# A change to a kernel

A Trainium2 kernel in raw Bass for eight cores. Each change is traced through the code before it is run; then its result is given, and at the end why.

## The inputs

From the reference program:

~~~python
D_MODEL = 1024
BATCH = 32
SEQ = 256
DEPTH = 2
DEC_BATCH = 4
DEC_SEQ = 2048
PAST_LEN = 256
GRID_W = 64
POOL_WIDTH = D_MODEL // 4
POOL_GROUPS = 4
POOL_GROUP_DIM = POOL_WIDTH // POOL_GROUPS
POOL_WINDOWS = (2, 4, 8, 16)
HY_WIDTH = D_MODEL // 4
HY_ORDER = 2
HY_DIRS = 2
HY_BANDS = 16
HY_EMB = 1 + 2 * HY_BANDS
HY_FFN = 64
HY_SHORT = 3
HY_TARGET = 1e-2
HY_FAST = 0.3
HY_SLOW = 1.5
NA_HEAD_DIM = 64
NA_WIDTH = D_MODEL // 2
NA_HEADS = NA_WIDTH // NA_HEAD_DIM
NA_MAX_KH = 8
NA_KW = 16
MIX_WIDTH = POOL_WIDTH + HY_WIDTH + NA_WIDTH
IN_WIDTH = POOL_WIDTH + (HY_ORDER + 1) * HY_WIDTH + 3 * NA_WIDTH
D_FF = 4 * D_MODEL
N_MOD = 6
NORM_EPS = 1e-6
Q_BLOCK = 128
def setup_inputs(seed: int = 0) -> dict:
    key = jax.random.key(seed)
    ks = jax.random.split(key, 32)
    f32 = jnp.float32
    D = D_MODEL
    def nrm(k, shape, scale):
        return scale * jax.random.normal(k, shape, f32)
    return {
        "x_prompt": nrm(ks[0], (BATCH, SEQ, D), 1.0),
        "x_sample": nrm(ks[1], (DEC_BATCH, DEC_SEQ, D), 1.0),
        "cache_k": nrm(ks[2], (DEC_BATCH, DEPTH, PAST_LEN, NA_HEADS, NA_HEAD_DIM), 1.0),
        "cache_v": nrm(ks[3], (DEC_BATCH, DEPTH, PAST_LEN, NA_HEADS, NA_HEAD_DIM), 1.0),
        "c": nrm(ks[4], (DEC_BATCH, D), 1.0),
        "c_ctx": nrm(ks[5], (D,), 1.0),
        "norm1_g": 1.0 + nrm(ks[6], (DEPTH, D), 0.02),
        "norm2_g": 1.0 + nrm(ks[7], (DEPTH, D), 0.02),
        "w_mod": nrm(ks[8], (DEPTH, D, N_MOD * D), 0.5 * D ** -0.5),
        "b_mod": nrm(ks[9], (DEPTH, N_MOD * D), 0.01),
        "w_in": nrm(ks[10], (DEPTH, D, IN_WIDTH), D ** -0.5),
        "pool_w": nrm(ks[11], (DEPTH, POOL_GROUPS, POOL_GROUP_DIM, POOL_GROUP_DIM), POOL_GROUP_DIM ** -0.5),
        "pool_scale": 1.0 + nrm(ks[12], (DEPTH, POOL_WIDTH), 0.1),
        "hy_conv_w": nrm(ks[13], (DEPTH, HY_SHORT, (HY_ORDER + 1) * HY_WIDTH), HY_SHORT ** -0.5),
        "hy_conv_b": nrm(ks[14], (DEPTH, (HY_ORDER + 1) * HY_WIDTH), 0.01),
        "hy_f1_w": nrm(ks[15], (DEPTH, HY_EMB, HY_FFN), 2.0 * HY_EMB ** -0.5),
        "hy_f1_b": nrm(ks[16], (DEPTH, HY_FFN), 0.1),
        "hy_f1_freq": 1.0 + nrm(ks[17], (DEPTH, HY_FFN), 0.1),
        "hy_f2_w": nrm(ks[18], (DEPTH, HY_FFN, HY_FFN), 2.0 * HY_FFN ** -0.5),
        "hy_f2_b": nrm(ks[19], (DEPTH, HY_FFN), 0.1),
        "hy_f2_freq": 1.0 + nrm(ks[20], (DEPTH, HY_FFN), 0.1),
        "hy_f3_w": nrm(ks[21], (DEPTH, HY_FFN, HY_DIRS * HY_ORDER * HY_WIDTH), HY_FFN ** -0.5),
        "hy_bias": nrm(ks[22], (DEPTH, HY_ORDER, HY_WIDTH), 0.1),
        "q_norm_g": 1.0 + nrm(ks[23], (DEPTH, NA_HEAD_DIM), 0.02),
        "k_norm_g": 1.0 + nrm(ks[24], (DEPTH, NA_HEAD_DIM), 0.02),
        "rel_bias": nrm(ks[25], (DEPTH, NA_HEADS, 2 * NA_MAX_KH - 1, 2 * NA_KW - 1), 0.1),
        "w_out": nrm(ks[26], (DEPTH, MIX_WIDTH, D), MIX_WIDTH ** -0.5),
        "w_up": nrm(ks[27], (DEPTH, D, D_FF), D ** -0.5),
        "w_down": nrm(ks[28], (DEPTH, D_FF, D), D_FF ** -0.5),
    }
~~~

## The kernel

This version passes the check below. Parts that the changes do not touch are left out, as marked.

~~~python
import numpy as np
import ml_dtypes
import concourse.bass as bass
import concourse.mybir as mybir
from concourse.bass_utils import run_bass_kernel_spmd
F32 = mybir.dt.float32
BF16 = mybir.dt.bfloat16
ALU = mybir.AluOpType
AF = mybir.ActivationFunctionType
AX = mybir.AxisListType
NPBF = ml_dtypes.bfloat16
D = 1024
NT = 2048
# ... lines 14 to 23 left out
PL = 94
# ... lines 25 to 30 left out
class Arena:
# ... lines 32 to 34 left out
        self.persist = self.BASE
# ... lines 36 to 53 left out
    def s(self, name, shape, dt):
        t = self._alloc(name, shape, dt, self.cur)
        self.cur += self._bytes(shape, dt)
        assert self.cur <= self.TOP, f"SBUF overflow at {name}: {self.cur}"
        return t
    def reset(self, to=None):
        self.cur = self.persist if to is None else to
    def at(self, name, shape, dt, off):
        return self._alloc(name, shape, dt, off)
    def mark(self):
        return self.cur
# ... lines 65 to 79 left out
        self.base = 0
    def at(self, n):
        return self.base + n
def build_nc():
    nc = bass.Bass("TRN2", target_bir_lowering=False)
    def din(name, shape, dt=F32):
        return nc.dram_tensor(name, list(shape), dt, kind="ExternalInput").ap()
# ... lines 87 to 95 left out
    f3_w = din("f3_w", [2, 64, 1024])
    small = din("small", [128, NV])
    sfilt_d = din("sfilt", [128, 4])
    gqk = din("gqk", [2, 128, 1024])
    gcol = din("gcol", [2, 128, 2])
    cachek = din("cachek", [2, 256, 512])
# ... lines 102 to 106 left out
    bias_d = din("biasbank", [2, 8, 128, 60 * 64], BF16)
# ... lines 108 to 116 left out
    v_out = nc.dram_tensor("vout", [2, NT, 512], F32, kind="ExternalOutput").ap()
    khat = nc.dram_tensor("khat", [2, 2, 8, 128, 1024], F32, kind="Internal").ap()
    pe, act, dve, pool, sp = nc.tensor, nc.scalar, nc.vector, nc.gpsimd, nc.sync
    A = Arena(nc)
# ... lines 121 to 125 left out
    BANKS = [psG[:, 0:512], psG[:, 512:1024], psO[:, :], psS0[:, 0:512], psS0[:, 512:1024],
# ... lines 127 to 145 left out
    def sig(name):
        if name not in sigs:
            sigs[name] = Sig(nc, name)
        return sigs[name]
    def closes(**counts):
        for name, n in counts.items():
            sigs[name].base += n
# ... lines 153 to 166 left out
    sp.dma_start(out=smallt[:, :], in_=small).then_inc(const_ld.h, 16)
    sp.dma_start(out=sfilt[:, :], in_=sfilt_d).then_inc(const_ld.h, 16)
    sp.dma_start(out=identb[:, :], in_=identb_d).then_inc(const_ld.h, 16)
    sp.dma_start(out=identf[:, :], in_=identf_d).then_inc(const_ld.h, 16)
    sp.dma_start(out=onesm[:, :], in_=onesm_d).then_inc(const_ld.h, 16)
# ... lines 172 to 177 left out
    wn_ld = sig("wn_ld")
    def pool_prefetch(kind, l, hh=0, parts=(0, 1, 2)):
        if kind == "pool":
            pool.dma_start(out=WN[:, :, 0:256], in_=wsrc(w_in[l], 0, D, 0, 256)).then_inc(wn_ld.h, 16)
            return 1
        if kind == "attn":
            for part in parts:
                c0 = 1024 + part * 512 + hh * 256
                pool.dma_start(out=WN[:, :, part * 256:(part + 1) * 256],
                               in_=wsrc(w_in[l], 0, D, c0, c0 + 256)).then_inc(wn_ld.h, 16)
            return len(parts)
        pool.dma_start(out=WN[:, :, :], in_=wsrc(w_in[l], 0, D, 256, 1024)).then_inc(wn_ld.h, 16)
        return 1
    ada_mm = sig("ada_mm")
    pm = BANKS[6]
    def pe_ada(wmt, j0, ncols, silu_c):
# ... lines 194 to 197 left out
        m.then_inc(ada_mm.h, 1)
    NADA = 6
    def prologue():
# ... lines 201 to 214 left out
        rstd, tmpn = norm_scratch(A.mark())
        wm = [A.s(f"wm{i}", [128, 8, 512], BF16) for i in range(2)]
        rnf_off = A.mark()
# ... lines 218 to 221 left out
        kst = [A.s(f"kst{i}", [128, 2, 512], F32) for i in range(2)]
# ... lines 223 to 229 stand in the diff
        fb = A.s("fb", [128, 2], F32)
        SB = [BANKS[0], BANKS[1]]
        EB, OB = BANKS[0], BANKS[1]
        KB = [BANKS[4], BANKS[5]]
# ... lines 234 to 237 left out
        flt_ld, w3_ld, wnt_ld, dec_ld = sig("flt_ld"), sig("w3_ld"), sig("wnt_ld"), sig("dec_ld")
# ... lines 239 to 245 stand in the diff
            sig("fb_done"), sig("kd_mm"), sig("kd_ev"), sig("abs_done"), sig("kn_mm"))
        rnf_done, rn_done, u_done, ad_done, ad_sub = (
            sig("rnf_done"), sig("rn_done"), sig("u_done"), sig("ad_done"), sig("ad_sub"))
# ... lines 249 to 257 stand in the diff
                sp.dma_start(out=w1[:, l * 64:(l + 1) * 64], in_=f1_w[l]).then_inc(flt_ld.h, 16)
            sp.wait_ge(w2_zero.h, w2_zero.at(1))
# ... lines 260 to 294 left out
        def pool_prog():
            def slab(sl):
                if sl >= 2:
                    pool.wait_ge(ada_mm.h, ada_mm.at(sl - 1))
                pool.dma_start(out=wm[sl % 2][:, :, :],
# ... lines 300 to 306 stand in the diff
                slab(sl)
# ... lines 308 to 320 left out
            return n_wn
        def pe_prog():
            def ada(sl):
                if sl == 0:
                    pe.wait_ge(silu_done.h, silu_done.at(1))
                pe.wait_ge(wm_ld[sl % 2].h, wm_ld[sl % 2].at(16 * (sl // 2 + 1)))
                pe_ada(wm[sl % 2], sl * 4, 4, silu_c)
            def taps(l, t):
# ... lines 329 to 340 stand in the diff
                    pe.wait_ge(wnt_ld.h, wnt_ld.at(16))
# ... lines 342 to 344 left out
                for cb in range(2):
                    m = pe.matmul(NB[cb], lhsT=wn[:, t, :], rhs=absk[g % 2][:, cb * 512:(cb + 1) * 512],
# ... lines 347 to 417 left out
        def act_prog():
# ... lines 419 to 434 left out
            def filters(n):
# ... lines 436 to 438 left out
                act.copy(out=ke[:, :], in_=EB).then_inc(ke_ev.h, 1)
                act.wait_ge(ko_mm.h, ko_mm.at(n + 1))
                act.copy(out=ko[:, :], in_=OB).then_inc(ko_ev.h, 1)
# ... lines 442 to 444 left out
            for n in range(16):
# ... lines 446 to 449 left out
                elif n == 8:
                    scale(1)
            for n in range(16, 32):
                filters(n)
                if n in (18, 20, 22, 24):
# ... lines 455 to 457 left out
                    act_squares(b, range(0, 8, 2))
# ... lines 459 to 461 left out
                if n in (24, 26, 28, 30):
                    for k in range(8):
# ... lines 464 to 469 stand in the diff
            for li in range(2):
# ... lines 471 to 554 left out
        n_wn = pool_prog()
# ... lines 556 to 558 left out
        closes(wm_ld0=16 * NADA // 2, wm_ld1=16 * NADA // 2, x_tr=32, x_ev0=16, x_ev1=16, flt_ld=80, w3_ld=32, wnt_ld=16, dec_ld=16, ada_mm=NADA, wn_ld=16 * n_wn)
        norm_closes(4)
        stage_barrier()
    def ada_rest(l, j0, j1):
        dve.tensor_tensor(out=modv[:, l, j0:j1], in0=pm[:, j0:j1], in1=sm(l * PL + C_BMOD + j0, j1 - j0),
                          op=ALU.add).then_inc(mod_sum.h, 1)
        mod_sum.base += 1
    def ada_scale(l, which):
        cg, cs = ((C_N1G, 8), (C_N2G, 32))[which]
        dve.wait_ge(mod_sum.h, mod_sum.base)
# ... lines 569 to 574 left out
    def norm_scratch(where=None):
        o = A.mark() if where is None else where
        rstd = [A.at(f"rstd{i}", [128, 512], F32, o + 2048 * i) for i in range(2)]
        tmpn = [A.at(f"tmpn{i}", [128, 512], F32, o + 4096 + 2048 * i) for i in range(2)]
# ... lines 579 to 587 stand in the diff
        bs = slice(b * 512, (b + 1) * 512)
        for k in ks:
# ... lines 590 to 619 left out
        closes(sqa_done=4, sqd_done=n_sqd, ssq_mm=4, ln_done=4, rstd_done=4, xs_done=32, hn_done=32)
    wo_ld, wo_mm, x_upd = sig("wo_ld"), sig("wo_mm"), sig("x_upd")
    def wout_load(l, wo, rows):
        for n, row0 in enumerate(rows):
            pool.dma_start(out=wo[:, 2 * n:2 * n + 2, :],
                           in_=wsrc(w_out[l], row0, row0 + 256, 0, D)).then_inc(wo_ld.h, 16)
        wo_ld.base += 16 * len(rows)
    def pe_wout(ys, wo):
        pe.wait_ge(wo_ld.h, wo_ld.base)
        for n in range(32):
            dc, b = n // 4, n % 4
            if n >= 4:
                pe.wait_ge(x_upd.h, x_upd.at(n - 3))
            for kc in range(4):
                m = pe.matmul(BANKS[n % 4], lhsT=wo[:, kc, dc * 128:(dc + 1) * 128],
                              rhs=ys[kc // 2][:, kc % 2, b * 512:(b + 1) * 512], start=(kc == 0), stop=(kc == 3))
            m.then_inc(wo_mm.h, 1)
    def dve_wout(l, gate_col):
        for n in range(32):
            dc, b = n // 4, n % 4
            bs = slice(b * 512, (b + 1) * 512)
            dve.wait_ge(wo_mm.h, wo_mm.at(n + 1))
# ... lines 642 to 647 stand in the diff
        ypT = A.s("ypT", [128, 2, NT], BF16)
        apool = A.s("apool", [128, 4, 3, 4, 128], BF16)
# ... lines 650 to 655 stand in the diff
        yp_mm, yp_ev = sig("yp_mm"), sig("yp_ev")
# ... lines 657 to 668 stand in the diff
            pe.wait_ge(wn_ld.h, wn_ld.base)
# ... lines 670 to 704 left out
        def act_prog():
            for i in range(0, 16, 2):
                act.wait_ge(up_mm.h, up_mm.at(i + 1))
                act.copy(out=upool[:, i, :], in_=BANKS[0][:, 0:256]).then_inc(up_ev0.h, 1)
# ... lines 709 to 713 left out
            for n in range(8):
                b, gp = n // 2, n % 2
                act.wait_ge(yp_mm.h, yp_mm.at(n + 1))
                act.activation(out=ypT[:, gp, b * 512:(b + 1) * 512], in_=BANKS[n % 4], func=AF.Identity,
                               scale=sm(lo + C_PSC + gp)).then_inc(yp_ev.h, 1)
# ... lines 719 to 729 left out
        n_wn = pool_prog()
        pe_prog()
        act_prog()
        dve_prog()
# ... lines 734 to 763 stand in the diff
        QKB = [BANKS[3], BANKS[4], BANKS[5]]
        VB = [BANKS[0], BANKS[1]]
        QTB, KTB = psT[:, 0:256], psO[:, :].bitcast(BF16)[:, 0:256]
        def bc64(t, first, n, width):
            a_ = t[:, :]
            return bass.AP(tensor=a_.tensor, offset=a_.offset + first, ap=[[width, 128], [1, n], [0, 64]])
        ebt_ld = [sig(f"ebt_ld{i}") for i in range(4)]
        gk_ld, gt_ld, kc_ld, vc_ld = sig("gk_ld"), sig("gt_ld"), sig("kc_ld"), sig("vc_ld")
        kc_tr, kct_done, qk_mm, v_mm = sig("kc_tr"), sig("kct_done"), sig("qk_mm"), sig("v_mm")
        gprod_done, v_ev, va_done, ss_done, rs_done = (
            sig("gprod_done"), sig("v_ev"), sig("va_done"), sig("ss_done"), sig("rs_done"))
# ... lines 775 to 802 stand in the diff
            def half(q):
                c0 = 3072 + (hh * 6 + q) * 256
                if q >= 2:
                    pool.wait_ge(ada_mm.h, ada_mm.at(q - 1))
                pool.dma_start(out=wmh[q % 2][:, :, :],
                               in_=wsrc(w_mod[l], 0, D, c0, c0 + 256)).then_inc(wm_ld[q % 2].h, 16)
            for q in range(min(2, NHALF)):
                half(q)
            pool.wait_ge(gk_ld.h, gk_ld.at(16))
            for i in range(16):
                p2 = i % 2
                if i in (5, 7, 9, 11) and NHALF:
# ... lines 815 to 829 stand in the diff
                                         in_=kc_tok[:, t, c * 128:(c + 1) * 128], identity=identb[:, :])
                m.then_inc(kc_tr.h, 1)
            pe.wait_ge(wn_ld.h, wn_ld.base)
            def mm(i):
                ts_ = slice(i * 128, (i + 1) * 128)
                if i >= 3:
                    pe.wait_ge(knr_done.h, knr_done.at(i - 2))
                for k in range(8):
                    m = pe.matmul(QKB[i % 3], lhsT=hT[:, k, ts_], rhs=WN[:, k, 0:512], start=(k == 0),
                                  stop=(k == 7))
                m.then_inc(qk_mm.h, 1)
                if i >= 2:
                    pe.wait_ge(v_ev.h, v_ev.at(i - 1))
                for k in range(8):
                    m = pe.matmul(VB[i % 2][:, 0:256], lhsT=hT[:, k, ts_], rhs=WN[:, k, 512:768],
                                  start=(k == 0), stop=(k == 7))
# ... lines 846 to 854 stand in the diff
                                     identity=identb[:, :])
                m.then_inc(q_tr.h, 1)
                if i >= 1:
                    pe.wait_ge(kt_done.h, kt_done.at(i))
                for c in range(2):
                    m = pe.transpose(out=KTB[:, c * 128:(c + 1) * 128],
                                     in_=qkb[i % 3][:, 256 + c * 128:256 + (c + 1) * 128], identity=identb[:, :])
# ... lines 862 to 873 stand in the diff
                    pe_ada(wmh[q % 2], 24 + (hh * 6 + q) * 2, 2, silu_c)
            tr(15)
        def act_qkv():
            def cached():
                act.wait_ge(kc_tr.h, kc_tr.at(1))
                act.wait_ge(gt_ld.h, gt_ld.at(16))
                for t in range(2):
                    act.activation(out=KcT[:, :, t * 128:(t + 1) * 128],
                                   in_=psT[:, t * 256:(t + 1) * 256].rearrange("p (c k) -> p c k", c=2),
                                   func=AF.Identity, scale=gtmp[:, 0:1]).then_inc(kct_done.h, 1)
            def kt(i):
# ... lines 885 to 887 left out
                act.activation(out=KT[:, :, i * 128:(i + 1) * 128],
                               in_=KTB.rearrange("p (c t) -> p c t", c=2), func=AF.Identity,
                               scale=gprod[:, 0:1]).then_inc(kt_done.h, 1)
            for i in range(16):
                p2 = i % 2
                act.wait_ge(qk_mm.h, qk_mm.at(i + 1))
                if i >= 2:
# ... lines 895 to 908 stand in the diff
                act.activation(out=rs[p2][:, :], in_=ss[p2][:, :], func=AF.Ln, scale=1.0 / 64.0,
                               bias=eps_ap).then_inc(ln_ss.h, 1)
                act.wait_ge(ln_ss.h, ln_ss.at(i + 1))
                act.activation(out=rs[p2][:, :], in_=rs[p2][:, :], func=AF.Exp,
                               scale=-0.5).then_inc(rs_done.h, 1)
                hl, part = i // 4, i % 4
                if part == 0:
                    act.wait_ge(ebt_ld[hl].h, ebt_ld[hl].at(16))
                act.activation(out=ebt[hl][:, part * 960:(part + 1) * 960],
                               in_=ebt[hl][:, part * 960:(part + 1) * 960], func=AF.Exp).then_inc(eb_exp.h, 1)
            kt(14)
            kt(15)
        def dve_qkv():
            dve.memset(Vaug[:, :, :, 64:65], 1.0)
            dve.wait_ge(gt_ld.h, gt_ld.at(16))
            dve.tensor_tensor(out=gprod[:, :], in0=gtmp[:, 0:1], in1=gtmp[:, 1:2],
                              op=ALU.mult).then_inc(gprod_done.h, 1)
            def qt(i):
                dve.wait_ge(q_tr.h, q_tr.at(i + 1))
                dve.tensor_copy(out=QT[:, :, i * 128:(i + 1) * 128],
                                in_=QTB.rearrange("p (c t) -> p c t", c=2)).then_inc(qt_done.h, 1)
            for i in range(16):
                p2 = i % 2
# ... lines 932 to 941 left out
                dve.tensor_tensor(out=qkb[i % 3][:, :].rearrange("p (h c) -> p h c", h=8),
                                  in0=QKB[i % 3].rearrange("p (h c) -> p h c", h=8),
                                  in1=bc64(rs[p2], 0, 8, 8), op=ALU.mult).then_inc(qkb_done.h, 1)
                if i >= 2:
                    dve.wait_ge(kn_done.h, kn_done.at(i - 1))
                dve.tensor_tensor(out=knr[p2][:, :].rearrange("p (h c) -> p h c", h=4),
                                  in0=QKB[i % 3][:, 256:512].rearrange("p (h c) -> p h c", h=4),
                                  in1=bc64(rs[p2], 4, 4, 8), op=ALU.mult).then_inc(knr_done.h, 1)
            qt(14)
            qt(15)
            if NHALF:
                dve.wait_ge(ada_mm.h, ada_mm.at(NHALF))
                ada_rest(l, 24 + hh * 12, 36 + hh * 12)
                if hh == 1:
# ... lines 956 to 961 left out
        pe.wait_ge(vc_ld.h, vc_ld.at(16))
# ... lines 963 to 985 stand in the diff
        step_of = {kind_n: s for s, kind_n in enumerate(STEPS)}
        last_key = [keys_of(i)[-1] for i in range(16)]
        last_use = [key_rows(j)[1] // 2 - 1 for j in range(16)]
        def head(hl):
            return hl // 2, slice((hl % 2) * 64, (hl % 2 + 1) * 64)
        def values_at(s):
            if not LAG <= s < 80 + LAG:
# ... lines 993 to 1015 stand in the diff
                pe.wait_ge(bm_done.h, bm_done.at(hl * 16 + last_key[i] + 1))
                if i % 4 == 0:
                    pe.wait_ge(sc_exp.h, sc_exp.at(hl * 20 + step_of["ctx", i // 4] + 1))
                    if u >= 2:
                        pe.wait_ge(yt_done.h, yt_done.at(u - 1))
                out = psOs[u % 2][:, (i % 4) * 65:(i % 4 + 1) * 65]
                for n, j in enumerate(keys_of(i)):
                    c0 = PAD + 128 * i - 64 * key_rows(j)[0]
                    pe.matmul(out, lhsT=PT[(hl * 16 + j) % NPT][:, c0:c0 + 128], rhs=Vaug[:, j, hl, :],
                              start=(n == 0), stop=False)
                for t in range(2):
                    m = pe.matmul(out, lhsT=PTc[u % 3][:, t, (i % 4) * 128:(i % 4 + 1) * 128], rhs=Vc[:, t, hl, :],
                                  start=False, stop=(t == 1))
                m.then_inc(pv_mm.h, 1)
# ... lines 1030 to 1036 left out
        def act_core():
            for s in range(80):
                hl, (kind, j) = s // 20, STEPS[s % 20]
                act.wait_ge(sc_mm.h, sc_mm.at(s + 1))
# ... lines 1041 to 1046 left out
                else:
                    g = hl * 16 + j
                    n = (key_rows(j)[1] - key_rows(j)[0]) * 64
                    if g >= NPT:
                        g_ = g - NPT
                        act.wait_ge(pv_mm.h, pv_mm.at(g_ // 16 * 16 + last_use[g_ % 16] + 1))
                    act.activation(out=PT[g % NPT][:, PAD:PAD + n], in_=psS[s % 3][:, 0:n], func=AF.Exp,
                                   scale=0.125).then_inc(sc_exp.h, 1)
        def dve_core():
            for t in PT:
                dve.memset(t[:, 0:PAD], 0.0)
            def out(u):
                o = psOs[u % 2][:, 0:260].rearrange("p (i c) -> p i c", c=65)
                hl, i0 = u // 4, u % 4 * 4
                dve.wait_ge(pv_mm.h, pv_mm.at(u * 4 + 4))
                dve.reciprocal(out=rcp[u % 2][:, :].rearrange("p (i c) -> p i c", c=1),
                               in_=o[:, :, 64:65]).then_inc(rcp_done.h, 1)
                dve.wait_ge(rcp_done.h, rcp_done.at(u + 1))
                dve.tensor_tensor(out=ytok[:, i0:i0 + 4, hl * 64:(hl + 1) * 64], in0=o[:, :, 0:64],
                                  in1=bc64(rcp[u % 2], 0, 4, 4), op=ALU.mult).then_inc(yt_done.h, 1)
            for s in range(80 + LAG):
                if s < 80:
                    hl, (kind, j) = s // 20, STEPS[s % 20]
                    if kind == "key":
                        n = (key_rows(j)[1] - key_rows(j)[0]) * 64
                        p = PT[(hl * 16 + j) % NPT][:, PAD:PAD + n]
                        dve.wait_ge(sc_exp.h, sc_exp.at(s + 1))
                        dve.tensor_tensor(out=p, in0=p, in1=ebt[hl][:, bias_col(j):bias_col(j) + n],
                                          op=ALU.mult).then_inc(bm_done.h, 1)
# ... lines 1076 to 1085 stand in the diff
        y_tr, y_ev0, y_ev1 = sig("y_tr"), sig("y_ev0"), sig("y_ev1")
        YB = [psT[:, 0:512], psO[:, :].bitcast(BF16)[:, 0:512], BANKS[5].bitcast(BF16)[:, 0:512],
              BANKS[6].bitcast(BF16)[:, 0:512]]
        def y_place(g):
            return ynaT[:, :, g * 256:(g + 1) * 256].rearrange("p c (i t) -> p c i t", i=2)
        def y_bank(g):
            return YB[g % 4].rearrange("p (c i t) -> p c i t", c=2, i=2)
        def pe_out():
# ... lines 1094 to 1102 left out
            if hh == 0:
# ... lines 1104 to 1106 left out
        def act_out():
            for g in range(0, 8, 2):
                act.wait_ge(y_tr.h, y_tr.at(g + 1))
                act.copy(out=y_place(g), in_=y_bank(g)).then_inc(y_ev0.h, 1)
# ... lines 1111 to 1119 left out
        closes(y_tr=8, y_ev0=4, y_ev1=4)
# ... lines 1121 to 1124 left out
    def hyena_phase(l, ynaT):
        A.reset()
        A.s("kept", [128, 2, NT], BF16)
        lo = l * PL
# ... lines 1129 to 1134 left out
        sp.dma_start(out=tab[:, 0, :, :], in_=tab_d[0].rearrange("p (a m) -> p a m", a=8)).then_inc(tab_ld.h, 16)
        sp.dma_start(out=tab[:, 1, :, :], in_=tab_d[1].rearrange("p (a m) -> p a m", a=8)).then_inc(tab_ld.h, 16)
        mark = A.mark()
# ... lines 1138 to 1185 left out
        closes(hu_mm=24, hu_ev=48, cv_step=18, cv_done=6)
        stage_barrier()
        A.reset(mark)
        WN_OFF = HT_OFF + 32768
        wo = A.at("wo", [128, 4, D], BF16, WN_OFF)
# ... lines 1191 to 1220 left out
        def every_other(t, cc, t0_, n=512):
            a_ = t[:, cc, t0_:t0_ + 1]
# ... lines 1223 to 1330 left out
        def dve_fft():
# ... lines 1332 to 1338 left out
            for o in range(2):
# ... lines 1340 to 1344 left out
                for j in range(8):
# ... lines 1346 to 1359 left out
                    def twice(r):
                        a_ = k[:, :, r, :]
# ... lines 1362 to 1417 left out
        closes(z_tr=16, z_ev0=8, z_ev1=8, f_mm=16, od_ev=16, xpm_done=16, u_done=16, uv_done=16, y_done=16, pm_done=32,
               ie_mm=16, io_mm=32, gst_done=16, ze_new=8, zo_new=8)
# ... lines 1420 to 1427 left out
    def mlp_phase(l, ys, wo):
# ... lines 1429 to 1437 left out
        up_mm, relu_done, sq_done, dn_mm, xm_upd = (
# ... lines 1439 to 1451 left out
        def pool_prog():
            def load(n):
                fg, kind, hf = loads[n]
# ... lines 1455 to 1475 left out
            n_wn = 0
# ... lines 1477 to 1482 left out
            for fg in range(4):
# ... lines 1484 to 1500 left out
                if fg == 0 and l + 1 < 2:
                    n_wn = pool_prefetch("pool", l + 1) + pool_prefetch("attn", l + 1, 0, (1, 2))
            return n_wn
        def pe_prog():
# ... lines 1505 to 1531 left out
            for fg in range(4):
# ... lines 1533 to 1554 left out
                for n in range(32):
# ... lines 1556 to 1558 left out
                    if dc >= 4 and wts[1] is None:
                        wts[1] = tile(fg, "dn", 1)
                    if n >= 4:
                        pe.wait_ge(xm_upd.h, xm_upd.at(fg * 32 + n - 3))
# ... lines 1563 to 1571 left out
                        ssq(b - 1, 1)
            if l == 0:
# ... lines 1574 to 1581 stand in the diff
                    act.wait_ge(sq_done.h, sq_done.at(g - 1))
                act.activation(out=rl[g % 2][:, :], in_=BANKS[g % 4], func=AF.Relu).then_inc(relu_done.h, 1)
# ... lines 1584 to 1603 left out
                act_shift(l, 1, 3, g - 8, tmpn)
            for g in range(16, 128):
# ... lines 1606 to 1613 stand in the diff
                        act_shift(l + 1, 0, b - 1, k, tmpn)
            act_rstd(3, QB[1], rstd)
            for k in range(8):
                act_shift(l + 1, 0, 3, k, tmpn)
        def dve_prog():
            for n in range(32):
# ... lines 1620 to 1622 left out
                dve.scalar_tensor_tensor(out=xT[:, dc, bs], in0=BANKS[n % 4], scalar=modv[:, l, 16 + dc:17 + dc],
                                         in1=xT[:, dc, bs], op0=ALU.mult, op1=ALU.add).then_inc(x_upd.h, 1)
# ... lines 1625 to 1628 left out
        def dve_down():
            for fg in range(4):
                for n in range(32):
                    dc, b = place(fg, "dn", n)
                    if l == 0 and fg == 1 and n == 12:
                        dve.wait_ge(ada_mm.h, ada_mm.at(6))
# ... lines 1635 to 1649 left out
        n_wn = pool_prog()
# ... lines 1651 to 1658 left out
        closes(up_mm=128, relu_done=128, act_done=128, dn_mm=128, xm_upd=128, wn_ld=16 * n_wn, ada_mm=NSLAB,
               wo_mm=32, x_upd=32)
# ... lines 1661 to 1665 left out
    def store_y():
# ... lines 1667 to 1681 left out
        def act_prog():
            for i in range(NTILE):
# ... lines 1684 to 1686 left out
                act.copy(out=yst[i % 2][:, 0:512], in_=BANKS[0]).then_inc(yo_ev0.h, 1)
# ... lines 1688 to 1702 left out
        dve_prog()
# ... lines 1704 to 1712 stand in the diff
    return nc
# ... lines 1714 to 1746 left out
def _pool_consts(L, nblk):
# ... lines 1748 to 1750 left out
    for g, wd in enumerate((2, 4, 8, 16)):
        lo = np.clip(tl - wd // 2, 0, L - 1)
# ... lines 1753 to 1766 left out
def _bias_bank(rel_bias, sample):
    out = np.full((2, 8, 128, 60 * 64), np.nan, np.float32)
    for j in range(16):
        lo, hi = key_rows(j)
# ... lines 1771 to 1783 left out
        c0 = bias_col(j)
# ... lines 1785 to 1804 left out
def make_in_maps(inp):
# ... lines 1806 to 1814 left out
    gqk = np.zeros((2, 128, 1024), np.float32)
    for l in range(2):
        gqk[l, :, 0:512] = np.tile(g["q_norm_g"][l], 8)[None, :]
        gqk[l, :, 512:1024] = np.tile(g["k_norm_g"][l], 8)[None, :]
    shared["gqk"] = gqk
    gcol = np.zeros((2, 128, 2), np.float32)
    for l in range(2):
        gcol[l, :, 0] = np.tile(g["q_norm_g"][l], 2)
        gcol[l, :, 1] = np.tile(g["k_norm_g"][l], 2)
# ... lines 1824 to 1827 left out
    for core in range(8):
# ... lines 1829 to 1832 left out
        for l in range(2):
            lo = l * PL
# ... lines 1835 to 1884 left out
~~~

## The check

Each version is built for the chip and then run in the instruction-level simulator with its race detector on. The run must end, and the outputs must be finite and agree with the reference within bounds. A version can fail by a data race, a semaphore race, a deadlock, NaN or inf, wrong values, a read of memory that it has not written, or a refusal by the build. The simulator fills memory that was never written with NaN and refuses most reads of bytes that still belong to an earlier tile. The race detector takes semaphore waits and drains, with what follows from them, as order. Queue order serves between TensorE's matmuls and transposes, except in the row-tile case below; on another engine it does not order a compute instruction's write after an earlier compute instruction's read, whatever the distance. It also counts as data races, when nothing orders them, two engines on one PSUM bank and 32-partition quadrant, reads included; two matmuls from different row tiles of one tiling mode into one bank and quadrant; and two Pool instructions in which different Q7 cores both read or both write the same 16 partitions, the cores being counted from each operand's start partition. A wait on an engine's compute instruction covers its earlier compute instructions. Most reads of SBUF or PSUM bytes last written under another tensor's name are refused, padding included.

## Change 1, to the kernel above

~~~diff
--- before.py
+++ after.py
@@ -223,7 +223,7 @@
         h2_off = A.mark()
         h2 = A.s("h2", [128, NT], BF16)
         xst = [A.at("xst0", [128, D], F32, rnf_off), A.at("xst1", [128, D], F32, h2_off)]
-        w3 = A.s("w3", [128, 1024], BF16)
+        w3 = [A.s(f"w3{i}", [128, 1024], BF16) for i in range(2)]
         w1 = A.s("w1", [33, 128], F32)
         w2 = A.s("w2", [128, 128], F32)
         sigm = A.s("sigm", [128, 8], F32)
@@ -239,7 +239,7 @@
         fw_ld = [sig(f"fw_ld{i}") for i in range(NR)]
         kh_st = [sig("kh_st0"), sig("kh_st1")]
         x_ld = [sig(f"x_ld{i}") for i in range(2)]
-        sg_done, silu_done, w2_zero = sig("sg_done"), sig("silu_done"), sig("w2_zero")
+        sg_done, silu_done, w2_zero, w3_zero = sig("sg_done"), sig("silu_done"), sig("w2_zero"), sig("w3_zero")
         sine_mm, sine_pre, sine_dve, sine_red, h_done = (
             sig("sine_mm"), sig("sine_pre"), sig("sine_dve"), sig("sine_red"), sig("h_done"))
         fb_done, kd_mm, kd_ev, abs_done, kn_mm = (
@@ -249,9 +249,9 @@
         ke_mm, ko_mm, ke_ev, ko_ev, kst_done, mod_done = (
             sig("ke_mm"), sig("ko_mm"), sig("ke_ev"), sig("ko_ev"), sig("kst_done"), sig("mod_done"))
         x_tr, x_ev0, x_ev1 = sig("x_tr"), sig("x_ev0"), sig("x_ev1")
-        def tokens(l, tile):
-            a_ = h2[l * 64:(l + 1) * 64, 256 * (tile % 8) + tile // 8:256 * (tile % 8) + tile // 8 + 1]
-            return bass.AP(tensor=a_.tensor, offset=a_.offset, ap=[[a_.ap[0][0], 64], [2, 128]])
+        def tokens(tile):
+            a_ = h2[:, 256 * (tile % 8) + tile // 8:256 * (tile % 8) + tile // 8 + 1]
+            return bass.AP(tensor=a_.tensor, offset=a_.offset, ap=[[a_.ap[0][0], 128], [2, 128]])
         def sp_prog():
             sp.dma_start(out=zT[:, :], in_=zT_d).then_inc(flt_ld.h, 16)
             for l in range(2):
@@ -300,7 +300,7 @@
                                in_=wsrc(w_mod[0], 0, D, sl * 512, (sl + 1) * 512)).then_inc(wm_ld[sl % 2].h, 16)
             slab(0)
             for l in range(2):
-                pool.dma_start(out=w3[l * 64:(l + 1) * 64, :], in_=f3_w[l]).then_inc(w3_ld.h, 16)
+                pool.dma_start(out=w3[l][l * 64:(l + 1) * 64, :], in_=f3_w[l]).then_inc(w3_ld.h, 16)
             slab(1)
             n_wn = pool_prefetch("pool", 0) + pool_prefetch("attn", 0, 0, (1, 2))
             for sl in range(2, NADA):
@@ -329,12 +329,12 @@
                 g = l * 16 + t
                 if g == 0:
                     pe.wait_ge(w3_ld.h, w3_ld.at(32))
+                    pe.wait_ge(w3_zero.h, w3_zero.at(2))
                     pe.wait_ge(h_done.h, h_done.at(2))
                 for cb in range(2):
                     if g >= 1:
                         pe.wait_ge(kd_ev.h, kd_ev.at(2 * g - 1 + cb))
-                    pe.matmul(KB[cb], lhsT=tokens(l, t), rhs=w3[l * 64:(l + 1) * 64, cb * 512:(cb + 1) * 512],
-                              start=True, stop=True).then_inc(kd_mm.h, 1)
+                    pe.matmul(KB[cb], lhsT=tokens(t), rhs=w3[l][:, cb * 512:(cb + 1) * 512], start=True, stop=True).then_inc(kd_mm.h, 1)
             def norm(l, t):
                 g = l * 16 + t
                 if g == 0:
@@ -464,6 +464,8 @@
                         act_shift(0, 0, (n - 24) // 2, k, tmpn)
         def dve_prog():
             dve.memset(w2[:, :], 0.0).then_inc(w2_zero.h, 1)
+            for l in range(2):
+                dve.memset(w3[l][(1 - l) * 64:(2 - l) * 64, :], 0.0).then_inc(w3_zero.h, 1)
             dve.wait_ge(sg_done.h, sg_done.at(1))
             dve.tensor_tensor(out=silu_c[:, :], in0=sigm[:, :], in1=sm(C_COND, 8),
                               op=ALU.mult).then_inc(silu_done.h, 1)
@@ -579,9 +581,11 @@
         if where is None:
             A.reset(o + 8192)
         return rstd, tmpn
-    def act_squares(b, ks):
+    def act_squares(b, ks, ready=None):
         bs = slice(b * 512, (b + 1) * 512)
         for k in ks:
+            if ready is not None:
+                act.wait_ge(ready[0], ready[1] + k)
             i = act.activation(out=hT[:, k, bs], in_=xT[:, k, bs], func=AF.Square)
         i.then_inc(sqa_done.h, 1)
     def dve_squares(b, ks):
@@ -642,6 +646,23 @@
             dve.scalar_tensor_tensor(out=xT[:, dc, bs], in0=BANKS[n % 4],
                                      scalar=modv[:, l, gate_col + dc:gate_col + dc + 1], in1=xT[:, dc, bs],
                                      op0=ALU.mult, op1=ALU.add).then_inc(x_upd.h, 1)
+    EBT_OFF = A.persist + 43200
+    def attn_tables():
+        ebt = [A.at(f"ebt{i}", [128, 60 * 64], BF16, EBT_OFF + 7680 * i) for i in range(4)]
+        o = EBT_OFF + 4 * 7680
+        return (ebt, A.at("kc_tok", [128, 2, 256], BF16, o), A.at("gkrow", [128, 256], F32, o + 1024),
+                A.at("gtmp", [128, 2], F32, o + 2048))
+    def sp_attn_tables(l, hh, tables):
+        ebt, _, gkrow, gtmp = tables
+        sp.dma_start(out=gkrow[:, :], in_=gqk[l, :, 512:768]).then_inc(sig("gk_ld").h, 16)
+        sp.dma_start(out=gtmp[:, :], in_=gcol[l]).then_inc(sig("gt_ld").h, 16)
+        for hl in range(4):
+            sp.dma_start(out=ebt[hl][:, :], in_=bias_d[l, hh * 4 + hl]).then_inc(sig(f"ebt_ld{hl}").h, 16)
+    def pool_attn_tables(l, hh, tables):
+        kc_tok = tables[1]
+        pool.dma_start(out=kc_tok[:, :, :],
+                       in_=cachek[l].rearrange("(t p) c -> p t c", p=128)[:, :, hh * 256:(hh + 1) * 256]
+                       ).then_inc(sig("kc_ld").h, 16)
     def pool_phase(l):
         A.reset()
         lo = l * PL
@@ -650,6 +671,7 @@
         wblk = A.s("wblk", [128, 2, 128], BF16)
         upool = A.s("upool", [128, 16, 256], BF16)
         pooledT = A.s("pooledT", [128, 2, NT], BF16)
+        tables = attn_tables()
         apool_ld, wblk_zero, wblk_ld = sig("apool_ld"), sig("wblk_zero"), sig("wblk_ld")
         up_mm, up_ev0, up_ev1 = sig("pup_mm"), sig("pup_ev0"), sig("pup_ev1")
         band_mm, band_ev0, band_ev1 = sig("band_mm"), sig("band_ev0"), sig("band_ev1")
@@ -657,12 +679,15 @@
         def sp_prog():
             sp.dma_start(out=apool[:, :, :, :, :],
                          in_=apool_d.rearrange("p (a r g t) -> p a r g t", a=4, r=3, g=4)).then_inc(apool_ld.h, 16)
+            assert A.mark() <= EBT_OFF
+            sp_attn_tables(l, 0, tables)
         def pool_prog():
             pool.wait_ge(wblk_zero.h, wblk_zero.at(1))
             for g in range(4):
                 gp, gl = g // 2, g % 2
                 pool.dma_start(out=wblk[gl * 64:(gl + 1) * 64, gp, gl * 64:(gl + 1) * 64],
                                in_=pool_w[l, g]).then_inc(wblk_ld.h, 16)
+            pool_attn_tables(l, 0, tables)
             pool.wait_ge(up_mm.h, up_mm.at(16))
             return pool_prefetch("attn", l, 0, (0,))
         def pe_prog():
@@ -734,30 +759,29 @@
         closes(apool_ld=16, wblk_zero=1, wblk_ld=64, pup_mm=16, pup_ev0=8, pup_ev1=8, band_mm=16, band_ev0=8,
                band_ev1=8, yp_mm=8, yp_ev=8, wn_ld=16 * n_wn)
         stage_barrier()
-        return ypT
-    def attn_phase(l, hh, ypT):
+        return ypT, tables
+    def attn_phase(l, hh, ypT, tables):
         A.reset()
         kept = A.s("kept", [128, 2, NT], BF16)
         QT = A.s("QT", [128, 2, NT], BF16)
         KT = A.s("KT", [128, 2, NT], BF16)
         Vaug = A.s("Vaug", [128, 16, 4, 65], BF16)
-        kc_tok = A.s("kc_tok", [128, 2, 256], BF16)
         KcT = A.s("KcT", [128, 2, 256], BF16)
         Vc = A.s("Vc", [128, 2, 4, 65], BF16)
         ytok = A.s("ytok", [128, 16, 256], BF16)
         gprod = A.s("gprod", [128, 1], F32)
-        gkrow = A.s("gkrow", [128, 256], F32)
-        ebt_off = A.mark()
-        ebt = [A.s(f"ebt{i}", [128, 60 * 64], BF16) for i in range(4)]
-        markB = A.mark()
-        gtmp = A.s("gtmp", [128, 2], F32)
+        tables = tables or attn_tables()
+        ebt, kc_tok, gkrow, gtmp = tables
+        ebt_off, markB = EBT_OFF, EBT_OFF + 4 * 7680
+        assert A.mark() <= EBT_OFF
+        A.reset(markB + 2080)
         sq = [A.s(f"sq{i}", [128, 512], F32) for i in range(2)]
         ss = [A.s(f"ss{i}", [128, 8], F32) for i in range(2)]
         rs = [A.s(f"rs{i}", [128, 8], F32) for i in range(2)]
         knr = [A.s(f"knr{i}", [128, 256], F32) for i in range(2)]
-        kn = [A.s(f"kn{i}", [128, 256], F32) for i in range(2)]
+        kn = [A.s(f"kn{i}", [128, 256], F32) for i in range(3)]
         qkb = [A.s(f"qkb{i}", [128, 512], BF16) for i in range(3)]
-        vf = [A.s(f"vf{i}", [128, 256], F32) for i in range(2)]
+        vf = [A.s(f"vf{i}", [128, 256], F32) for i in range(3)]
         wmh = [A.s(f"wmh{i}", [128, 8, 256], BF16) for i in range(2)] if l == 0 else []
         wm_ld = [sig(f"wm_ld{i}") for i in range(2)]
         NHALF = 6 if l == 0 else 0
@@ -775,28 +799,25 @@
         sq_done, qkb_done, knr_done, kn_done, q_tr, k_tr, qt_done, kt_done = (
             sig("sq_done"), sig("qkb_done"), sig("knr_done"), sig("kn_done"), sig("q_tr"), sig("k_tr"),
             sig("qt_done"), sig("kt_done"))
-        v_st = [sig("v_st0"), sig("v_st1")]
-        k_st = [sig("k_st0"), sig("k_st1")]
+        v_st = [sig(f"v_st{i}") for i in range(3)]
+        k_st = [sig(f"k_st{i}") for i in range(3)]
         ln_ss, eb_exp = sig("ln_ss"), sig("eb_exp")
         def sp_qkv():
-            sp.dma_start(out=gkrow[:, :], in_=gqk[l, :, 512:768]).then_inc(gk_ld.h, 16)
-            sp.dma_start(out=gtmp[:, :], in_=gcol[l]).then_inc(gt_ld.h, 16)
-            for hl in range(4):
-                sp.dma_start(out=ebt[hl][:, :], in_=bias_d[l, hh * 4 + hl]).then_inc(ebt_ld[hl].h, 16)
+            if hh == 1:
+                sp_attn_tables(l, hh, tables)
             for i in range(16):
                 ts_ = slice(i * 128, (i + 1) * 128)
                 sp.wait_ge(v_ev.h, v_ev.at(i + 1))
-                sp.dma_start(out=v_out[l, ts_, hh * 256:(hh + 1) * 256], in_=vf[i % 2][:, :]).then_inc(v_st[i % 2].h, 16)
+                sp.dma_start(out=v_out[l, ts_, hh * 256:(hh + 1) * 256], in_=vf[i % 3][:, :]).then_inc(v_st[i % 3].h, 16)
                 sp.wait_ge(kn_done.h, kn_done.at(i + 1))
                 sp.dma_start(out=k_out[l, ts_, hh * 256:(hh + 1) * 256],
-                             in_=kn[i % 2][:, :]).then_inc(k_st[i % 2].h, 16)
-            for i in range(2):
-                sp.wait_ge(v_st[i].h, v_st[i].at(128))
-                sp.wait_ge(k_st[i].h, k_st[i].at(128))
+                             in_=kn[i % 3][:, :]).then_inc(k_st[i % 3].h, 16)
+            for i in range(3):
+                sp.wait_ge(v_st[i].h, v_st[i].at(16 * len(range(i, 16, 3))))
+                sp.wait_ge(k_st[i].h, k_st[i].at(16 * len(range(i, 16, 3))))
         def pool_qkv():
-            pool.dma_start(out=kc_tok[:, :, :],
-                           in_=cachek[l].rearrange("(t p) c -> p t c", p=128)[:, :, hh * 256:(hh + 1) * 256]
-                           ).then_inc(kc_ld.h, 16)
+            if hh == 1:
+                pool_attn_tables(l, hh, tables)
             pool.dma_start(out=Vc[:, :, :, :],
                            in_=cachev[l].rearrange("(t p) (h c) -> p t h c", p=128, c=65)[:, :, hh * 4:(hh + 1) * 4, :]
                            ).then_inc(vc_ld.h, 16)
@@ -815,15 +836,16 @@
                     half((i - 1) // 2)
                 pool.wait_ge(v_ev.h, v_ev.at(i + 1))
                 pool.tensor_copy(out=Vaug[:, i, :, 0:64],
-                                 in_=vf[p2][:, :].rearrange("p (h c) -> p h c", h=4)).then_inc(va_done.h, 1)
+                                 in_=vf[i % 3][:, :].rearrange("p (h c) -> p h c", h=4)).then_inc(va_done.h, 1)
                 pool.wait_ge(knr_done.h, knr_done.at(i + 1))
-                if i >= 2:
-                    pool.wait_ge(k_st[p2].h, k_st[p2].at(16 * (i // 2)))
-                pool.tensor_tensor(out=kn[p2][:, :], in0=knr[p2][:, :], in1=gkrow[:, :],
+                if i >= 3:
+                    pool.wait_ge(k_st[i % 3].h, k_st[i % 3].at(16 * (i // 3)))
+                pool.tensor_tensor(out=kn[i % 3][:, :], in0=knr[p2][:, :], in1=gkrow[:, :],
                                    op=ALU.mult).then_inc(kn_done.h, 1)
         def pe_qkv():
             def cached():
                 pe.wait_ge(kc_ld.h, kc_ld.at(16))
+                pe.wait_ge(qt_done.h, qt_done.at(6))
                 for t in range(2):
                     for c in range(2):
                         m = pe.transpose(out=psT[:, (t * 2 + c) * 128:(t * 2 + c + 1) * 128],
@@ -846,9 +868,9 @@
                 m.then_inc(v_mm.h, 1)
             def tr(i):
                 pe.wait_ge(qkb_done.h, qkb_done.at(i + 1))
-                if i == 0:
+                if i == 6:
                     pe.wait_ge(kct_done.h, kct_done.at(2))
-                else:
+                if i >= 1:
                     pe.wait_ge(qt_done.h, qt_done.at(i))
                 for c in range(2):
                     m = pe.transpose(out=QTB[:, c * 128:(c + 1) * 128], in_=qkb[i % 3][:, c * 128:(c + 1) * 128],
@@ -862,12 +884,12 @@
                 m.then_inc(k_tr.h, 1)
             mm(0)
             mm(1)
-            cached()
             for i in range(1, 16):
                 if i + 1 < 16:
                     mm(i + 1)
-                if i >= 1:
-                    tr(i - 1)
+                tr(i - 1)
+                if i == 6:
+                    cached()
                 if i >= 4 and i % 2 == 0 and NHALF:
                     q = i // 2 - 2
                     pe.wait_ge(wm_ld[q % 2].h, wm_ld[q % 2].at(16 * (q // 2 + 1)))
@@ -895,14 +917,14 @@
                     act.wait_ge(ss_done.h, ss_done.at(i - 1))
                 act.activation(out=sq[p2][:, :], in_=QKB[i % 3], func=AF.Square).then_inc(sq_done.h, 1)
                 act.wait_ge(v_mm.h, v_mm.at(i + 1))
-                if i >= 2:
-                    act.wait_ge(v_st[p2].h, v_st[p2].at(16 * (i // 2)))
-                    act.wait_ge(va_done.h, va_done.at(i - 1))
-                act.copy(out=vf[p2][:, :], in_=VB[p2][:, 0:256]).then_inc(v_ev.h, 1)
-                if i == 1:
-                    cached()
+                if i >= 3:
+                    act.wait_ge(v_st[i % 3].h, v_st[i % 3].at(16 * (i // 3)))
+                    act.wait_ge(va_done.h, va_done.at(i - 2))
+                act.copy(out=vf[i % 3][:, :], in_=VB[p2][:, 0:256]).then_inc(v_ev.h, 1)
                 if i >= 2:
                     kt(i - 2)
+                if i == 7:
+                    cached()
                 act.wait_ge(ss_done.h, ss_done.at(i + 1))
                 if i >= 2:
                     act.wait_ge(knr_done.h, knr_done.at(i - 1))
@@ -963,23 +985,19 @@
         closes(ebt_ld0=16, ebt_ld1=16, ebt_ld2=16, ebt_ld3=16, gk_ld=16, gt_ld=16, kc_ld=16, vc_ld=16, kc_tr=1,
                kct_done=2, qk_mm=16, v_mm=16, gprod_done=1, v_ev=16, va_done=16, ss_done=16, rs_done=16,
                sq_done=16, qkb_done=16, knr_done=16, kn_done=16, q_tr=16, k_tr=16, qt_done=16, kt_done=16,
-               v_st0=128, v_st1=128, k_st0=128, k_st1=128, ln_ss=16, eb_exp=16, ada_mm=NHALF)
+               v_st0=96, v_st1=80, v_st2=80, k_st0=96, k_st1=80, k_st2=80, ln_ss=16, eb_exp=16, ada_mm=NHALF)
         for s_ in wm_ld:
             s_.base += 16 * (NHALF // 2)
         stage_barrier()
         A.reset(markB)
-        n_wn = pool_prefetch("attn", l, 1) if hh == 0 else pool_prefetch("hyena", l)
-        wn_ld.base += 16 * n_wn
-        if hh == 0:
-            wo = A.at("wo", [128, 4, D], BF16, ebt_off)
-            pool.wait_ge(sig("bm_done").h, sig("bm_done").at(32))
-            wout_load(l, wo, (0, 512))
         NPT, PAD, LAG = 8, 64, 2
         PT = [A.s(f"PT{i}", [128, PAD + 768], BF16) for i in range(NPT)]
         PTc = [A.s(f"PTc{i}", [128, 2, 512], BF16) for i in range(3)]
+        KZ = [[A.s(f"KZ{h}_{i}", [128, 256], BF16) for i in range(3)] for h in range(2)]
         rcp = [A.s(f"rcp{i}", [128, 4], F32) for i in range(2)]
         psS = [psS0[:, :], psS1[:, :], psG[:, :]]
         psOs = [psO[:, :], psT[:, :].bitcast(F32)]
+        kz_zero, kz_done = sig("kz_zero"), sig("kz_done")
         sc_mm, sc_exp, bm_done, pv_mm, rcp_done, yt_done = (
             sig("sc_mm"), sig("sc_exp"), sig("bm_done"), sig("pv_mm"), sig("rcp_done"), sig("yt_done"))
         STEPS = [("ctx", u // 5) if u % 5 == 0 else ("key", u - 1 - u // 5) for u in range(20)]
@@ -993,23 +1011,53 @@
                 return []
             hl, (kind, j) = (s - LAG) // 20, STEPS[(s - LAG) % 20]
             return [(hl, i) for i in range(16) if kind == "key" and last_key[i] == j]
+        def pool_core():
+            for s in range(80):
+                hl, (kind, j) = s // 20, STEPS[s % 20]
+                c, pr = head(hl)
+                if s in (0, 10):
+                    h = s // 10
+                    for t in KZ[h]:
+                        pool.memset(t[(1 - h) * 64:(2 - h) * 64, :], 0.0).then_inc(kz_zero.h, 1)
+                if s >= 3:
+                    pool.wait_ge(sc_mm.h, sc_mm.at(s - 2))
+                if kind == "ctx":
+                    pool.tensor_copy(out=KZ[hl % 2][s % 3][pr, :], in_=KcT[pr, c, :]).then_inc(kz_done.h, 1)
+                else:
+                    pool.tensor_copy(out=KZ[hl % 2][s % 3][pr, 0:128],
+                                     in_=KT[pr, c, j * 128:(j + 1) * 128]).then_inc(kz_done.h, 1)
+                if s in (5, 13, 17):
+                    if hh == 0:
+                        wn_ld.base += 16 * pool_prefetch("attn", l, 1, ((5, 13, 17).index(s),))
+                    elif s == 5:
+                        wn_ld.base += 16 * pool_prefetch("hyena", l)
+                if s == 50 and hh == 0:
+                    pool.wait_ge(bm_done.h, bm_done.at(32))
+                    wout_load(l, wo, (0, 512))
+        if hh == 0:
+            wo = A.at("wo", [128, 4, D], BF16, ebt_off)
         def pe_core():
+            pe.wait_ge(kz_zero.h, kz_zero.at(3))
             def scores(s):
                 hl, (kind, j) = s // 20, STEPS[s % 20]
-                c, pr = head(hl)
+                c = hl // 2
+                keys = KZ[hl % 2][s % 3]
+                if s == 20:
+                    pe.wait_ge(kz_zero.h, kz_zero.at(6))
+                pe.wait_ge(kz_done.h, kz_done.at(s + 1))
                 if s >= 3:
                     pe.wait_ge(sc_exp.h, sc_exp.at(s - 2))
                 if kind == "ctx":
                     for t in range(2):
-                        m = pe.matmul(psS[s % 3][:, t * 512:(t + 1) * 512], lhsT=KcT[pr, c, t * 128:(t + 1) * 128],
-                                      rhs=QT[pr, c, j * 512:(j + 1) * 512], start=True, stop=True)
+                        m = pe.matmul(psS[s % 3][:, t * 512:(t + 1) * 512], lhsT=keys[:, t * 128:(t + 1) * 128],
+                                      rhs=QT[:, c, j * 512:(j + 1) * 512], start=True, stop=True)
                 else:
                     lo, hi = key_rows(j)
                     n = (hi - lo) * 64
                     for c0 in range(0, n, 512):
                         c1 = min(n, c0 + 512)
-                        m = pe.matmul(psS[s % 3][:, c0:c1], lhsT=KT[pr, c, j * 128:(j + 1) * 128],
-                                      rhs=QT[pr, c, lo * 64 + c0:lo * 64 + c1], start=True, stop=True)
+                        m = pe.matmul(psS[s % 3][:, c0:c1], lhsT=keys[:, 0:128],
+                                      rhs=QT[:, c, lo * 64 + c0:lo * 64 + c1], start=True, stop=True)
                 m.then_inc(sc_mm.h, 1)
             def values(hl, i):
                 u = hl * 4 + i // 4
@@ -1076,10 +1124,11 @@
                 for hl, i in values_at(s):
                     if i % 4 == 3:
                         out(hl * 4 + i // 4)
+        pool_core()
         pe_core()
         act_core()
         dve_core()
-        closes(sc_mm=80, sc_exp=80, bm_done=64, pv_mm=64, rcp_done=16, yt_done=16)
+        closes(kz_zero=6, kz_done=80, sc_mm=80, sc_exp=80, bm_done=64, pv_mm=64, rcp_done=16, yt_done=16)
         stage_barrier()
         A.reset(markB)
         ynaT = A.s("ynaT", [128, 2, NT], BF16) if hh == 0 else kept
@@ -1574,8 +1623,7 @@
                 ssq(3, 1)
         def act_prog():
             def squares(b):
-                act.wait_ge(x_upd.h, x_upd.at(8 * b + 8))
-                act_squares(b, range(8))
+                act_squares(b, range(8), (x_upd.h, x_upd.at(8 * b + 1)))
             def relu(g):
                 act.wait_ge(up_mm.h, up_mm.at(g + 1))
                 if g >= 2:
@@ -1606,8 +1654,7 @@
                 relu(g)
         def act_next_norm():
             for b in range(4):
-                act.wait_ge(xm_upd.h, xm_upd.at(96 + 8 * b + 8))
-                act_squares(b, range(8))
+                act_squares(b, range(8), (xm_upd.h, xm_upd.at(96 + 8 * b + 1)))
                 if b >= 1:
                     act_rstd(b - 1, QB[(b - 1) % 2], rstd)
                     for k in range(8):
@@ -1704,9 +1751,9 @@
         sp_prog()
     prologue()
     for l in range(2):
-        ypT = pool_phase(l)
-        attn_phase(l, 0, ypT)
-        ynaT = attn_phase(l, 1, None)
+        ypT, tables = pool_phase(l)
+        attn_phase(l, 0, ypT, tables)
+        ynaT = attn_phase(l, 1, None, None)
         ys, wo = hyena_phase(l, ynaT)
         mlp_phase(l, ys, wo)
     store_y()
~~~

### Trace

1. The hunks in order.
- `w3` becomes two [128, 1024] tiles, adding 2048 bytes. `w3_zero` is new.
- `tokens(tile)` spans 128 partitions. The Pool loads go to `w3[l]`.
- `taps` waits on `w3_zero` and contracts over K=128. DVE adds two memsets.
- `act_squares` gains `ready`, a wait per chunk.
- `attn_tables` fixes `ebt`, `kc_tok`, `gkrow` and `gtmp` at `EBT_OFF`. `pool_phase` loads them for hh=0.
- `attn_phase` takes the tables, and `kn` and `vf` get three slots with `v_st`/`k_st` to match.
- `cached()` moves to i=6 on PE and i=7 on ACT.
- The core gains `KZ` tiles filled by Pool, `kz_zero` and `kz_done`. Scores use K=128, and the prefetches and `wout_load` move into `pool_core`.
- The mlp squares pass `ready`. Callers pass `tables`.

2. Filter taps. For l=0 DMA fills partitions 0:64 of `w3[0]` and the memset `(1 - l) * 64:(2 - l) * 64` fills 64:128; for l=1 these swap. The halves are disjoint and PE waits for `w3_ld` 32 and `w3_zero` 2. The source is float32 and the tile BF16; the cast is issued from Pool, as the Trainium skill's DMA page requires. The largest column in `tokens` is 256·7+1+2·127 = 2047, inside 2048. Rows of the other layer are multiplied by zero, so h2 must be finite there; the old code read both halves behind the same single wait `h_done.at(2)`. That count therefore had to cover both layers already. `w3_zero` is used only in the prologue, which runs once, so whether it is closed does not matter.

3. `ready`. In mlp, b=0 waits for 1+0 through 1+7 = 8; b=3 ends at 25+7 = 32, the old final count. The question is whether update 8b+k+1 belongs to chunk k. The mapping lines (1620 on, and `place`) are left out. The old wait at 8b+8 shows that blocks are eight updates each; the order of dc within a block is unseen. For the next norm, ACT has already run `relu` through g=127, after `up_mm` 128, so the up matmuls no longer read hT.

4. Table addresses. The attention sum before `EBT_OFF` is 4·8192 + 8320 + 1024 + 1040 + 4 = 43156; with 32-byte padding it is 43200. Both meet `A.mark() <= EBT_OFF`. The pool phase holds 8192+12288+512+8192+8192 = 37376, below it. Tables end at 30720+1024+1024+8, and `A.reset(markB + 2080)` starts past them. Attention growth is about 2 KiB for the added `kn` and `vf`; the limit and other sizes are left out, so no total can be formed.

5. Table names. For hh=0 the handles written in `pool_phase` are returned and read in `attn_phase`, so the bytes carry the same name. For hh=1 `tables or attn_tables()` makes new ones, and both loaders run before use. Semaphore bases are closed only in attention, so 16 is met once for each load. The loads begin after the stage barrier that closes the previous phase.

6. Three slots. For i=3, ACT waits `v_st[0]` 16 and `va_done` 1, which is va(0); for i=15, `v_st[0]` 80 and `va_done` 13, va(12). Pool's `k_st` wait has the same counts. Totals are 6, 5 and 5 stores, so closes of 96, 80 and 80 agree.

7. `cached()` and psT. psT[:, 0:256] is also QTB. PE waits `qt_done.at(6)`, so qt(5) has read QTB before cached transposes write. tr(6) waits `kct_done` 2, so ACT has read all of psT. The removed wait at tr(0) is not needed, because cached no longer precedes it.

8. Is there a cycle at that point? PE at loop i=6 issues mm(7), tr(5), then blocks on qt(5). ACT at iteration 7 issues `sq_done` 8 and v_ev 8, runs kt(5) on `k_tr` 6 (from tr(5)), then blocks on `kc_tr`. DVE iteration 7 should run qt(5) (the tail calls are qt(14) and qt(15)). If qt precedes the wait on `rs_done` 8, it needs only `sq_done` 8, and the chain moves. If it follows that wait, ACT cannot supply rs and all three stop. Lines 932 to 941 decide and are left out. Pool's half(3) at i=7 waits `ada_mm` 2, issued after cached on PE, but DVE iteration 7's start needs only earlier Pool trips, such as va(4) and kn(4).

9. KZ contents. head(0) and head(2) use partitions 0:64 of KZ[0], with 64:128 zeroed; heads 1 and 3 use 64:128 of KZ[1], with 0:64 zeroed. PE waits `kz_zero` 3 at start and 6 at s=20. Each score waits `kz_done.at(s+1)`. A ctx step reads 256 columns, all copied; a key step reads 128, all copied. QT has both heads written, so the other head adds finite values times zero.

10. KZ reuse. At s=3 Pool waits `sc_mm` 1, step 0's matmul. At s=79 it waits 77, step 76. Pool core mapping: accesses to partitions 64:128 of KZ, KT and KcT all start at 64, so the same Q7 cores serve them. Memsets touch the half that copies never write. Pool uses SBUF only.

11. Pool order in the core. At s=50 it waits `bm_done` 32, which needs `sc_exp` through step 39; `kz_done` already reached 51 there. No cycle follows. `wo` is 8192 bytes, over ebt0 and 512 bytes of ebt1; bm 32 ends use of heads 0 and 1. WN is rewritten after the barrier that ends its readers, and the base totals 48 for hh=0 (three parts) and 16 for hh=1.

12. Core space: PT 13312, PTc 6144, KZ 3072 and rcp 32 to 64 give about 22.6 KB from `markB`. The qkv buffers for l=0 reach higher, so this adds no new peak. Closes `kz_zero=6, kz_done=80` match the increments.

13. Weighing. No printed line fails. The riskiest new access is `cached()` writing psT amid the QTB stream; `pe.wait_ge(qt_done.h, qt_done.at(6))` and the `kct_done` wait at i == 6 close it. Open are the place of qt in DVE's loop (a deadlock if late), the dc order behind `ready`, and the space total. The forecast is a pass.

Verdict before the run: it passes the check (chance of passing: 78 in 100).

### Result

The version passed the check. It also gave the right result on a Trainium2 chip.

## Why change 1 passed

A near version read memory that it had not written, or went out of bounds:

~~~text
RuntimeError: Attempt to read data for sbuf tensor gtmp_85_3170 (id: 90) accessed memory that's potentially conflicting with
  - gtmp_63_2686 (line 40, 
~~~

From that version to this one:

~~~diff
--- before.py
+++ after.py
@@ -653,12 +653,12 @@
         return (ebt, A.at("kc_tok", [128, 2, 256], BF16, o), A.at("gkrow", [128, 256], F32, o + 1024),
                 A.at("gtmp", [128, 2], F32, o + 2048))
-    def sp_attn_tables(l, hh):
-        ebt, _, gkrow, gtmp = attn_tables()
+    def sp_attn_tables(l, hh, tables):
+        ebt, _, gkrow, gtmp = tables
         sp.dma_start(out=gkrow[:, :], in_=gqk[l, :, 512:768]).then_inc(sig("gk_ld").h, 16)
         sp.dma_start(out=gtmp[:, :], in_=gcol[l]).then_inc(sig("gt_ld").h, 16)
         for hl in range(4):
             sp.dma_start(out=ebt[hl][:, :], in_=bias_d[l, hh * 4 + hl]).then_inc(sig(f"ebt_ld{hl}").h, 16)
-    def pool_attn_tables(l, hh):
-        kc_tok = attn_tables()[1]
+    def pool_attn_tables(l, hh, tables):
+        kc_tok = tables[1]
         pool.dma_start(out=kc_tok[:, :, :],
                        in_=cachek[l].rearrange("(t p) c -> p t c", p=128)[:, :, hh * 256:(hh + 1) * 256]
@@ -672,4 +672,5 @@
         upool = A.s("upool", [128, 16, 256], BF16)
         pooledT = A.s("pooledT", [128, 2, NT], BF16)
+        tables = attn_tables()
         apool_ld, wblk_zero, wblk_ld = sig("apool_ld"), sig("wblk_zero"), sig("wblk_ld")
         up_mm, up_ev0, up_ev1 = sig("pup_mm"), sig("pup_ev0"), sig("pup_ev1")
@@ -680,5 +681,5 @@
                          in_=apool_d.rearrange("p (a r g t) -> p a r g t", a=4, r=3, g=4)).then_inc(apool_ld.h, 16)
             assert A.mark() <= EBT_OFF
-            sp_attn_tables(l, 0)
+            sp_attn_tables(l, 0, tables)
         def pool_prog():
             pool.wait_ge(wblk_zero.h, wblk_zero.at(1))
@@ -687,5 +688,5 @@
                 pool.dma_start(out=wblk[gl * 64:(gl + 1) * 64, gp, gl * 64:(gl + 1) * 64],
                                in_=pool_w[l, g]).then_inc(wblk_ld.h, 16)
-            pool_attn_tables(l, 0)
+            pool_attn_tables(l, 0, tables)
             pool.wait_ge(up_mm.h, up_mm.at(16))
             return pool_prefetch("attn", l, 0, (0,))
@@ -759,6 +760,6 @@
                band_ev1=8, yp_mm=8, yp_ev=8, wn_ld=16 * n_wn)
         stage_barrier()
-        return ypT
-    def attn_phase(l, hh, ypT):
+        return ypT, tables
+    def attn_phase(l, hh, ypT, tables):
         A.reset()
         kept = A.s("kept", [128, 2, NT], BF16)
@@ -770,5 +771,6 @@
         ytok = A.s("ytok", [128, 16, 256], BF16)
         gprod = A.s("gprod", [128, 1], F32)
-        ebt, kc_tok, gkrow, gtmp = attn_tables()
+        tables = tables or attn_tables()
+        ebt, kc_tok, gkrow, gtmp = tables
         ebt_off, markB = EBT_OFF, EBT_OFF + 4 * 7680
         assert A.mark() <= EBT_OFF
@@ -803,5 +805,5 @@
         def sp_qkv():
             if hh == 1:
-                sp_attn_tables(l, hh)
+                sp_attn_tables(l, hh, tables)
             for i in range(16):
                 ts_ = slice(i * 128, (i + 1) * 128)
@@ -816,5 +818,5 @@
         def pool_qkv():
             if hh == 1:
-                pool_attn_tables(l, hh)
+                pool_attn_tables(l, hh, tables)
             pool.dma_start(out=Vc[:, :, :, :],
                            in_=cachev[l].rearrange("(t p) (h c) -> p t h c", p=128, c=65)[:, :, hh * 4:(hh + 1) * 4, :]
@@ -1750,7 +1752,7 @@
     prologue()
     for l in range(2):
-        ypT = pool_phase(l)
-        attn_phase(l, 0, ypT)
-        ynaT = attn_phase(l, 1, None)
+        ypT, tables = pool_phase(l)
+        attn_phase(l, 0, ypT, tables)
+        ynaT = attn_phase(l, 1, None, None)
         ys, wo = hyena_phase(l, ynaT)
         mlp_phase(l, ys, wo)
~~~

The easiest place to break was the early loading of the attention tables. For hh=0 the DMAs into `ebt`, `kc_tok`, `gkrow` and `gtmp` run in `pool_phase`, while the reads are in `attn_phase`. The check refuses most reads of bytes last written under another tensor's name, even at the same address.

The line that keeps it right is `return ypT, tables`, followed by `attn_phase(l, 0, ypT, tables)` and `tables = tables or attn_tables()`: the handles that the DMAs wrote are the handles that attention reads. For hh=1 one fresh set is made and passed to both loaders.

In the near version each of `sp_attn_tables`, `pool_attn_tables` and `attn_phase` called `attn_tables()` itself, and each call allocates new tensors by `A.at`. The message names `gtmp_85_3170` as read and `gtmp_63_2686` as the conflicting tensor: two names for `gtmp`, whose offset `o + 2048` is the same on every call. The rule is the check's own, and the message shows it applied.

The other main risk was `psT`, shared by `QTB` and the cached transposes. `pe.wait_ge(qt_done.h, qt_done.at(6))` and the `kct_done` wait at `i == 6` order those accesses.

The trace in hindsight. The forecast was right. Step 5 decided it: "the bytes carry the same name".

Step 6's counts hold: the line is `va_done.at(i - 2)`, which gives 1 for i=3 and 13 for i=15.

Step 3 left the chunk order behind `ready` open, step 8 the place of `qt` in DVE's loop, and step 4 the space total; all rested on left-out lines. The pass settles all three for the simulator: no deadlock, no race and no overflow. Step 2's finite `h2` rested on the old wait and is settled likewise. The right result on the chip agrees.

To carry over. When loads of fixed-address tiles move into an earlier phase of a raw kernel, check that the reader uses the very handles that the DMA wrote, since a second allocation at the same offset is another tensor to the check.
